# Transformer trunk: FFN, differential and stick-breaking attention, gated delta mixer

A Trainium2 kernel in Tile, and a series of changes to it. Each change is traced through the code, then its result is given.

The kernel keeps the activations feature-major in eight SBUF tiles of 128 by 512 and runs norms, FFN layers, an attention mixer and a gated delta mixer over them. Projections split each fp32 operand into a high and a low F32R part, and `mm3` accumulates three products in a PSUM tile of one 2 KiB bank; tag `mm` has two slots, `pa` and `pb` three each. In the delta mixer, heads go in four pairs, and `blend` merges generators by a time value: a filler of projections advances one step per unit, and the stages in `PLAN` start at given times with given pitches. Tile derives the semaphores and gives each tile a slot of its tag at the first write. Matmuls issued through `Ordered` keep program order, so the order in which `blend` emits them decides which waits can be met.

## The inputs

The reference program's inputs, by name, type and shape:

~~~text
x: float32 [1, 512, 1024]
ffn1_norm: float32 [2, 1024]
ffn1_w_gate: float32 [2, 1024, 2816]
ffn1_w_up: float32 [2, 1024, 2816]
ffn1_w_down: float32 [2, 2816, 1024]
mix_norm: float32 [2, 1024]
att_w_in: float32 [1, 1024, 3072]
diff_lambda: float32 [1, 4, 64]
diff_subln: float32 [1, 128]
att_w_out: float32 [1, 1024, 1024]
gdn_w_in: float32 [1, 1024, 4112]
gdn_conv_w: float32 [1, 4, 3072]
gdn_a_log: float32 [1, 8]
gdn_dt_bias: float32 [1, 8]
gdn_norm: float32 [1, 128]
gdn_w_out: float32 [1, 1024, 1024]
ffn2_norm: float32 [2, 1024]
ffn2_w_gate: float32 [2, 1024, 2816]
ffn2_w_up: float32 [2, 1024, 2816]
ffn2_w_down: float32 [2, 2816, 1024]
final_norm: float32 [1024]
~~~

## The kernel

This version passes the check below. Parts that the changes do not touch are left out, as marked.

~~~python
import math
from contextlib import ExitStack, nullcontext
import concourse.bass as bass
import concourse.tile as tile
from concourse import mybir
from concourse.hw_specs import get_activation_tables
from concourse.masks import make_identity
from concourse._compat import with_exitstack
F32 = mybir.dt.float32
F32R = mybir.dt.float32r
AF = mybir.ActivationFunctionType
ALU = mybir.AluOpType
P = 128
T = 512
D = 1024
KC = D // P
FF = 2816
NF = FF // P
NB = T // P
EPS = 1e-6
NEG = -1e30
EXP_LN_SET = list(get_activation_tables("trn2")).index("natural_log_exp_and_others")
NRAW, NSPL = 3, 3
BASE = 32
BPITCH = BASE * P + BASE
TPITCH = P // BASE * BPITCH
HPITCH = NB * TPITCH
NBLK = NB * P // BASE
ORDER = (3, 2, 1, 0)
W_DIFF, W_SB = 2, 3
PLAN = (
    ("decays", 0, 0, 0), ("prep", 0, 10.5, 3), ("turned", 0, 23.5, 1), ("base", 0, 21.5, .8),
    ("decays", 1, 46.5, 1), ("decays", 2, 50.5, 1), ("decays", 3, 54.5, 1),
    ("prep", 1, 60.5, 3), ("base", 1, 72.5, .8), ("scan", 0, 84.5, 1.7),
    ("turned", 1, 120.5, 1), ("gated", 0, 122.5, 1), ("scan", 1, 124.5, 2),
    ("prep", 2, 126.5, 3), ("base", 2, 138.5, .8),
    ("turned", 2, 164.5, 1), ("gated", 1, 168.5, 1), ("scan", 2, 186.5, 2),
    ("prep", 3, 194.5, 3), ("base", 3, 206.5, .8),
    ("turned", 3, 226.5, 1), ("gated", 2, 241.5, 1), ("scan", 3, 244.5, 1.4), ("gated", 3, 271.5, 1),
)
def interleave(chains, width):
    chains = list(chains)
    live = []
    while chains or live:
        while chains and len(live) < width:
            live.append(chains.pop(0))
        for c in list(live):
            if next(c, live) is live:
                live.remove(c)
def blend(*streams):
    live = [[first, i, pitch, iter(steps)] for i, (steps, first, pitch) in enumerate(streams)]
    while live:
        s = min(live)
        if next(s[3], live) is live:
            live.remove(s)
        else:
            s[0] += s[2]
def side_by_side(*chains):
    live = list(chains)
    while live:
        live = [c for c in live if next(c, live) is not live]
        yield
def in_turn(*chains):
    for c in chains:
        yield from c
class Ordered:
    def __init__(self, tc):
        self.tc, self.engine = tc, tc.nc.tensor
    def matmul(self, *args, **kw):
        return self.tc.keep_in_program_order(self.engine.matmul(*args, **kw))
    def transpose(self, **kw):
        return self.tc.keep_in_program_order(self.engine.transpose(**kw))
class Trunk:
    def __init__(self, ctx, tc):
        self.tc = tc
        self.nc = tc.nc
        self.const = ctx.enter_context(tc.tile_pool(name="const", bufs=1))
        self.xp = ctx.enter_context(tc.tile_pool(name="xp", bufs=1))
        self.wp = ctx.enter_context(tc.tile_pool(name="wp", bufs=4))
        self.np_ = ctx.enter_context(tc.tile_pool(name="np", bufs=2))
        self.ps = ctx.enter_context(tc.tile_pool(name="ps", bufs=2, space=bass.MemoryType.PSUM))
        self.dram = ctx.enter_context(tc.tile_pool(name="dr", bufs=1, space=bass.MemoryType.DRAM))
        self.ahead, self.pending, self.pin = [], [], None
        self.te = self.nc.tensor
        self.x = [self.xp.tile([P, T], F32, name=f"x{c}") for c in range(KC)]
        self.consts()
    def consts(self):
        nc, c = self.nc, self.const
        self.ident = c.tile([P, P], F32, name="ident")
        make_identity(nc, self.ident)
        self.ones = c.tile([P, P], F32, name="ones")
        nc.vector.memset(self.ones, 1.0)
        self.half = {}
        for e in (-0.5, 0.5):
            self.half[e] = c.tile([P, NB], F32, name=f"half{e > 0}")
            nc.vector.memset(self.half[e], e)
    def mm_ps(self):
        return self.ps.tile([P, T], F32, tag="mm", name="mm")
    def a_ps(self):
        return self.ps.tile([P, T], F32, tag="pa", name="pa", bufs=3)
    def b_ps(self):
        return self.ps.tile([P, T], F32, tag="pb", name="pb", bufs=3)
    def load_cols(self, name, srcs, queue):
        nc = self.nc
        n = sum(s.shape[0] for s in srcs)
        raw = self.np_.tile([P, P], F32, tag="colraw", name="colraw")
# ... lines 107 to 112 left out
        t = self.const.tile([P, n], F32, name=name)
        nc.scalar.copy(out=t, in_=ps[:, :n])
        return t
    def rpow(self, out, in_, n, e=-0.5):
        self.nc.gpsimd.tensor_tensor(out, in_, self.half[e][:, :n], op=ALU.pow)
    def panel(self, src, a, b):
# ... lines 119 to 121 left out
        raw = self.wp.tile([P, 1024], F32, tag="raw", name="raw", bufs=NRAW)
        v = raw[:, :a * b].rearrange("p (a b) -> p a b", b=b)
        nc.sync.dma_start(v, src)
        h = self.wp.tile([P, 1024], F32R, tag="wh", name="wh", bufs=NSPL)
        l = self.wp.tile([P, 1024], F32R, tag="wl", name="wl", bufs=NSPL)
# ... lines 127 to 131 left out
    def mm3(self, out, lhs, rhs, start, stop):
        (lh, ll), (rh, rl) = lhs, rhs
        self.te.matmul(out, lhsT=lh, rhs=rh, start=start, stop=False)
        self.te.matmul(out, lhsT=lh, rhs=rl, start=False, stop=False)
        self.te.matmul(out, lhsT=ll, rhs=rh, start=False, stop=stop)
    def exp_ln_tables(self):
        nc = self.nc
        ld = nc.scalar.add_instruction(mybir.InstLoadActFuncSet(
            name=nc.get_next_instruction_name(), act_func_set_id=EXP_LN_SET, ins=[], outs=[]))
        dep = mybir.DependencyInfo(mybir.DependencyClass.NoSync, mybir.DependencyReason.DATA)
        self.tc.add_manual_dep(ld.ins, self.last_act.ins.name, dep, reason="tables")
        return ld, dep
    def fetch_x(self, x, b0, b1):
        for b in range(b0, b1):
            self.last_x = self.nc.sync.dma_start(self.xin[b], x[b * P:(b + 1) * P, :])
    def turn_x(self):
        self.xps = [f() for f in (self.mm_ps, self.mm_ps) + (self.a_ps, self.b_ps) * 3]
        for b in range(NB):
            for c in range(KC):
                self.nc.tensor.transpose(out=self.xps[c][:, b * P:(b + 1) * P],
                                         in_=self.xin[b][:, c * P:(c + 1) * P],
                                         identity=self.ident)
    def ahead_of(self, w):
        self.ahead.append(self.panel(self.rows_half(w, 0, 0), 4, 256))
    def split(self, pool, tagh, tagl, src, gain=None, bufs=None):
        nc = self.nc
        kw = {} if bufs is None else {"bufs": bufs}
        h = pool.tile([P, T], F32R, tag=tagh, name=tagh, **kw)
        l = pool.tile([P, T], F32R, tag=tagl, name=tagl, **kw)
        if gain is None:
            nc.scalar.copy(out=h, in_=src)
            nc.vector.tensor_tensor(l, src, h.bitcast(F32), op=ALU.subtract)
        else:
            nc.scalar.activation(h, src, AF.Copy, scale=gain)
            nc.vector.scalar_tensor_tensor(l, src, gain, h.bitcast(F32), ALU.mult, ALU.subtract)
        return h, l
    def prenorm(self, gain, src=None):
        nc = self.nc
# ... lines 170 to 177 left out
        acc = self.np_.tile([P, T], F32, tag="acc", name="acc", bufs=1)
        nc.scalar.activation(acc, self.x[0], AF.Square)
        for c in range(1, KC):
            sq = self.np_.tile([P, T], F32, tag="sq", name="sq")
            nc.scalar.activation(sq, self.x[c], AF.Square)
            nc.vector.tensor_tensor(acc, acc, sq, op=ALU.add)
        self.pending = [lambda: self.norm_cols(acc), lambda: self.norm_rows()]
    def slot(self):
        if self.pending:
            self.pin = self.pending.pop(0)()
    def placed(self):
        return self.tc.issue_after(self.pin) if self.pin else nullcontext()
    def norm_cols(self, acc):
        nc = self.nc
        ps = self.a_ps()
        for b in range(NB):
            mm = nc.tensor.matmul(ps[:, b:b + 1], lhsT=acc[:, b * P:(b + 1) * P],
                                  rhs=self.ones[:, :1], start=b == 0, stop=b == NB - 1)
            self.tc.keep_in_program_order(mm)
        ms = self.np_.tile([P, NB], F32, tag="ms", name="ms")
        nc.vector.tensor_scalar(ms, ps[:, :NB], 1.0 / D, EPS, ALU.mult, ALU.add)
        self.rt = self.np_.tile([P, NB], F32, tag="rt", name="rt")
        self.rpow(self.rt, ms, NB)
        return mm.ins
    def norm_rows(self):
        nc = self.nc
        ps = self.a_ps()
        dg = self.np_.tile([P, T], F32, tag="sq", name="dg")
        for b in range(NB):
            s = slice(b * P, (b + 1) * P)
            nc.vector.tensor_scalar(dg[:, s], self.ident, self.rt[:, b:b + 1], None, ALU.mult)
            mm = nc.tensor.matmul(ps[:, s], lhsT=self.ones, rhs=dg[:, s],
                                  start=b == 0, stop=b == NB - 1)
            self.tc.keep_in_program_order(mm)
        self.rb = self.np_.tile([P, T], F32, tag="rb", name="rb", bufs=1)
        self.normed = nc.vector.tensor_copy(self.rb, ps).ins
        return mm.ins
    def rows_half(self, w, kh, col):
        return w[kh * 512:(kh + 1) * 512, col:col + 256].rearrange("(k p) c -> p k c", p=P)
    def proj_pair(self, w, col, mk=None):
        ps = []
        for _ in self.proj_steps(ps, w, col, mk):
            pass
        return ps
    def proj_steps(self, ps, w, col, mk=None):
        ps.extend(f() for f in mk or (self.mm_ps, self.mm_ps))
        for kh in range(2):
            h, l = self.panel(self.rows_half(w, kh, col), 4, 256)
            for j in range(2):
                s = slice(j * P, (j + 1) * P)
                for k in range(4):
                    kk = kh * 4 + k
                    with self.placed():
                        self.mm3(ps[j], (h[:, k, s], l[:, k, s]), self.xn[kk],
                                 kk == 0, kk == KC - 1)
                    yield
                if kh + j:
                    self.slot()
        self.pin = None
    def proj_tok(self, w, col):
# ... lines 238 to 249 left out
        return ps
    def add_out(self, *args):
        for _ in self.out_steps(*args):
            pass
    def out_steps(self, parts, w, row0, factor, mk):
        nc = self.nc
        n, grp = len(parts), len(mk)
        kk = 1024 // (grp * P)
        for d0 in range(0, KC, grp):
            ps = [f() for f in mk]
            for f0 in range(0, n, kk):
                m = min(kk, n - f0)
                h, l = self.panel(w[row0 + f0 * P:row0 + (f0 + m) * P, d0 * P:(d0 + grp) * P]
                                  .rearrange("(k p) c -> p k c", p=P), m, grp * P)
                for d in range(grp):
                    s = slice(d * P, (d + 1) * P)
                    for k in range(m):
                        f = f0 + k
                        self.mm3(ps[d], (h[:, k, s], l[:, k, s]), parts[f], f == 0, f == n - 1)
                        if f == n - 1:
                            x = self.x[d0 + d]
                            nc.vector.scalar_tensor_tensor(x, ps[d], factor, x, ALU.mult, ALU.add)
                        yield
    def ffn(self, wg, wu, wd, last=None):
        nc = self.nc
        with ExitStack() as st:
            pool = st.enter_context(self.tc.tile_pool(name="ffn", bufs=2))
            f0 = 0
            for size in (12, 10):
                hid = []
                for f in range(f0, f0 + size, 2):
                    g = self.proj_pair(wg, f * P)
                    u = self.proj_pair(wu, f * P, (self.a_ps, self.b_ps))
                    for j in range(2):
                        gr = pool.tile([P, T], F32, tag="gr", name="gr")
                        nc.vector.tensor_tensor(gr, g[j], self.rb, op=ALU.mult)
                        sg = pool.tile([P, T], F32, tag="sg", name="sg")
                        self.last_act = nc.scalar.activation(sg, gr, AF.Silu)
                        ur = pool.tile([P, T], F32, tag="ur", name="ur")
                        nc.vector.tensor_tensor(ur, u[j], self.rb, op=ALU.mult)
                        hd = pool.tile([P, T], F32, tag="hd", name="hd")
# ... lines 291 to 299 left out
    def to_tokens(self, pool):
        nc = self.nc
        self.xt = []
        for b in range(NB):
            t = pool.tile([P, D], F32, name=f"xt{b}", bufs=1)
# ... lines 305 to 311 left out
            self.xt.append(t)
    def add_tok(self, parts, w, row0, factor, after=None):
        nc = self.nc
        n = len(parts)
# ... lines 316 to 334 left out
    def finish(self, pool, gain, out):
        nc = self.nc
        gb = pool.tile([P, D], F32, name="gfin", bufs=1)
        nc.scalar.dma_start(gb, gain.rearrange("(o d) -> o d", o=1).broadcast_to([P, D]))
        sums = [pool.tile([P, 2], F32, name=f"fss{b}", bufs=1) for b in range(NB)]
        halves = slice(0, T), slice(T, D)
        def step(b, hf):
            x, ss = self.xt[b], sums[b]
            sq = self.np_.tile([P, T], F32, tag="sq", name="sq")
# ... lines 344 to 349 left out
            ms = pool.tile([P, 1], F32, tag="fms", name="fms")
            nc.vector.scalar_tensor_tensor(ms, ss[:, 1:2], 1.0 / D, ss[:, 0:1], ALU.mult, ALU.add)
            r = pool.tile([P, 1], F32, tag="fr", name="fr")
# ... lines 353 to 358 left out
    def even_mixer(self, gain, w_in, lamp, subln, w_out, layer):
# ... lines 360 to 362 left out
        with ExitStack() as st:
            pool = st.enter_context(self.tc.tile_pool(name="att", bufs=2))
            one = st.enter_context(self.tc.tile_pool(name="att1", bufs=1))
            ld, dep = self.exp_ln_tables()
            qp = self.proj_pair(w_in, 0)
            with self.tc.issue_after(self.normed):
                lp = one.tile([P, 256], F32, name="lp")
                nc.scalar.dma_start(lp, lamp.rearrange("a b -> (a b)").rearrange("(o d) -> o d", o=1)
                                    .broadcast_to([P, 256]))
                pr = one.tile([P, 2, 64], F32, name="lpr")
                lpv = lp.rearrange("p (a t d) -> p a t d", a=2, t=2)
                nc.vector.tensor_tensor(pr, lpv[:, :, 0], lpv[:, :, 1], op=ALU.mult)
                ls = one.tile([P, 2], F32, name="ls")
                nc.vector.tensor_reduce(ls, pr, mybir.AxisListType.X, ALU.add)
                le = one.tile([P, 2], F32, name="le")
                ex = nc.scalar.activation(le, ls, AF.Exp)
                self.tc.add_manual_dep(ex.ins, ld.ins.name, dep, reason="tables")
                lam = one.tile([P, 1], F32, name="lam")
                nc.vector.tensor_tensor(lam, le[:, 0:1], le[:, 1:2], op=ALU.subtract)
                nc.vector.tensor_scalar(lam, lam, lam_init, None, ALU.add)
                di = pool.tile([P, T], mybir.dt.int32, tag="s", name="di", bufs=4)
                nc.gpsimd.iota(di, pattern=[[-1, T]], base=384, channel_multiplier=1)
                dist = one.tile([P, T], F32, name="dist")
                nc.vector.tensor_copy(dist, di)
                nc.scalar.activation(dist, dist, AF.Abs)
                chm = one.tile([P, T], F32, name="chm")
                nc.vector.memset(chm, 0.0)
                nc.vector.memset(chm[0:64, 448:512], NEG)
                strict = one.tile([P, T], F32, name="strict")
                nc.gpsimd.memset(strict, 0.0)
                nc.gpsimd.affine_select(out=strict, in_=strict, pattern=[[-1, T]],
                                        compare_op=ALU.is_gt, fill=NEG, base=384, channel_multiplier=1)
                sub8 = one.tile([P, 1], F32, name="sub8")
                nc.vector.tensor_scalar(sub8, subln, 1.0 - lam_init, None, ALU.mult)
            mix = [None] * 8
            for grp in range(4):
                diff = grp < 2
                base = 0 if diff else 1536
                hp = grp % 2
                if grp:
                    qp = self.proj_pair(w_in, base + hp * 256)
                qT, kT = [], []
                for j in range(2):
                    t = pool.tile([P, T], F32, tag="qT", name="qT", bufs=4)
                    nc.vector.scalar_tensor_tensor(t, qp[j], 0.125 if diff else 128 ** -0.5,
                                                   self.rb, ALU.mult, ALU.mult)
                    qT.append(t)
                kp = self.proj_pair(w_in, base + 512 + hp * 256)
                for j in range(2):
                    t = pool.tile([P, T], F32, tag="kT", name="kT", bufs=4)
                    nc.vector.tensor_tensor(t, kp[j], self.rb, op=ALU.mult)
                    kT.append(t)
                vp = self.proj_tok(w_in, base + 1024 + hp * 256)
                v = []
                for b in range(NB):
                    t = one.tile([P, 256], F32, name=f"v{b}", tag=f"v{b}", bufs=2)
                    nc.scalar.activation(t, vp[b // 2][:, (b % 2) * 256:(b % 2 + 1) * 256],
                                         AF.Copy, scale=self.rt[:, b:b + 1])
                    v.append(t)
                hs = [hp * 2 + j for j in range(2)]
                if diff:
                    Hs = [self.diff_head(pool, h) for h in hs]
                    for h, H in zip(hs, Hs):
                        nc.vector.scalar_tensor_tensor(H["bias"], dist, -2.0 ** (-2 * (h + 1)), chm,
                                                       ALU.mult, ALU.add)
                    interleave([self.diff_block(pool, Hs[j], h, i, qT[j], kT[j], v, lam)
                                for i in ORDER for j, h in enumerate(hs)], W_DIFF)
                    for h, H in zip(hs, Hs):
                        mix[h] = self.diff_finish(pool, one, H, h, sub8)
                else:
                    for h in hs:
                        mix[4 + h] = one.tile([P, T], F32, name=f"mf{4 + h}")
                    interleave([self.sb_block(pool, mix[4 + h], h, i, qT[j], kT[j], v, strict)
                                for i in ORDER for j, h in enumerate(hs)], W_SB)
            self.mix_out(mix, w_out)
    def mix_out(self, mix, w_out):
        for a, b in ((0, 6), (6, 8)):
            sp = [self.split(self.xp, f"xnh{h}", f"xnl{h}", mix[h]) for h in range(a, b)]
            self.add_out(sp, w_out, a * P, 1.0, (self.mm_ps, self.mm_ps))
    def diff_head(self, pool, h):
        bias = pool.tile([P, T], F32, tag="bias", name="bias")
        return dict(ss=pool.tile([P, NB], F32, tag="ss", name="ss"), bias=bias,
                    osb=pool.tile([P, T], F32, tag="osb", name="osb"))
    def diff_block(self, pool, H, h, i, qT, kT, v, lam):
# ... lines 447 to 449 left out
        for c in range(2):
            ps = self.b_ps()
            pr = slice(c * 64, (c + 1) * 64)
            nc.tensor.matmul(ps[:, :n], lhsT=qT[pr, i * P:(i + 1) * P], rhs=kT[pr, :n],
                             start=True, stop=True)
            s = pool.tile([P, T], F32, tag="s", name="s", bufs=4)
            nc.vector.tensor_tensor(s[:, :n], ps[:, :n], H["bias"][:, (3 - i) * P:], op=ALU.add)
            ss.append(s)
            yield
        for s in ss:
            mx = pool.tile([P, 1], F32, tag="mx", name="mx", bufs=4)
            nc.vector.tensor_reduce(mx, s[:, :n], mybir.AxisListType.X, ALU.max, negate=True)
            e = pool.tile([P, T], F32, tag="e", name="e", bufs=6)
            sm = pool.tile([P, 1], F32, tag="sm", name="sm", bufs=4)
            nc.scalar.activation(e[:, :n], s[:, :n], AF.Exp, bias=mx, accum_out=sm)
            r = pool.tile([P, 1], F32, tag="rsm", name="rsm", bufs=6)
            nc.vector.reciprocal(r, sm)
# ... lines 467 to 482 left out
        sq = pool.tile([P, P], F32, tag="osq", name="osq")
# ... lines 484 to 486 left out
    def diff_finish(self, pool, one, H, h, sub8):
        nc = self.nc
        osb = H["osb"]
        ms = pool.tile([P, NB], F32, tag="ms", name="ms")
        nc.vector.tensor_scalar(ms, H["ss"], 1.0 / P, EPS, ALU.mult, ALU.add)
        r = pool.tile([P, NB], F32, tag="rms", name="rms")
# ... lines 493 to 498 left out
        mf = one.tile([P, T], F32, name=f"mf{h}")
        nc.scalar.activation(mf, pt, AF.Copy, scale=sub8)
        return mf
    def trans_block(self, pool, a, i):
        nc = self.nc
        n = (i + 1) * P
        pt = self.a_ps()
        for j in range(i + 1):
            s = slice(j * P, (j + 1) * P)
            nc.tensor.transpose(out=pt[:, s], in_=a[:, s], identity=self.ident)
        aT = pool.tile([P, T], F32, tag="aT", name="aT", bufs=3)
        nc.any.tensor_copy(aT[:, :n], pt[:, :n])
        return aT
    def sb_block(self, pool, mf, h, i, qT, kT, v, strict):
# ... lines 513 to 517 left out
        z = pool.tile([P, T], F32, tag="z", name="z", bufs=3)
        nc.vector.tensor_tensor(z[:, :n], ps[:, :n], strict[:, (3 - i) * P:], op=ALU.add)
        e = pool.tile([P, T], F32, tag="e", name="e", bufs=6)
# ... lines 521 to 525 left out
        s = pool.tile([P, T], F32, tag="s", name="s", bufs=4)
        nc.vector.scalar_tensor_tensor(s[:, :n], z[:, :n], 0.0, e[:, :n], ALU.max, ALU.add)
        yield
        r = pool.tile([P, T], F32, tag="r", name="r", bufs=3)
        nc.vector.tensor_tensor_scan(r[:, :n][:, ::-1], self.ones[:, 0:1].broadcast_to([P, n]),
                                     s[:, :n][:, ::-1], 0.0, ALU.mult, ALU.add)
        yield
        nc.vector.tensor_tensor(r[:, :n], z[:, :n], r[:, :n], op=ALU.subtract)
        nc.scalar.activation(r[:, :n], r[:, :n], AF.Exp)
        yield
        aT = self.trans_block(pool, r, i)
        yield
        po = self.a_ps()
        for j in range(i + 1):
            nc.tensor.matmul(po[:, :P], lhsT=v[j][:, h % 2 * P:(h % 2 + 1) * P],
# ... lines 541 to 543 left out
    def odd_mixer(self, gain, w_in, conv, a_log, dt_bias, gnorm, w_out):
        nc = self.nc
        H = 8
        self.prenorm(gain)
        with ExitStack() as st:
            pool = st.enter_context(self.tc.tile_pool(name="gdn", bufs=2))
            one = st.enter_context(self.tc.tile_pool(name="gdn1", bufs=1))
            self.te = Ordered(self.tc)
            n = H // 2
            Ks = [[{}, {}] for _ in range(n)]
            keys, queries, values = (
                lambda p, sec=sec: self.gdn_proj(pool, Ks[p], sec, p, w_in, conv)
                for sec in (1, 0, 2))
            gate = lambda p: self.gdn_gate(pool, Ks[p], p, w_in)
            out = lambda p: self.gdn_out(Ks[p], p, w_out)
            prep = lambda p: side_by_side(*(self.gdn_keys(pool, G, 2 * p + j, K)
                                            for j, K in enumerate(Ks[p])))
            base = lambda p: self.gdn_base(pool, G, Ks[p])
            turned = lambda p: (self.gdn_values(pool, K) for K in Ks[p])
            scan = lambda p: side_by_side(*(self.gdn_head(pool, G, 2 * p + j, K)
                                            for j, K in enumerate(Ks[p])))
            gated = lambda p: (self.gdn_gated(pool, K, gnorm) for K in Ks[p])
            decays = lambda p: self.gdn_decays(pool, one, G, 2 * p, 2 * p + 2)
            G = {}
            blend((keys(0), 0, 1))
            ba = self.gdn_gates(pool, w_in)
            blend((queries(0), 0, 1))
            self.gdn_setup(pool, one, G, ba, a_log, dt_bias)
            filler = in_turn(*(f(p) for f, p in (
                (values, 0), (keys, 1), (queries, 1), (values, 1), (gate, 0), (keys, 2), (queries, 2),
                (values, 2), (gate, 1), (out, 0), (keys, 3), (queries, 3), (values, 3), (gate, 2),
                (out, 1), (gate, 3), (out, 2))))
            stages = dict(decays=decays, prep=prep, base=base, turned=turned, scan=scan, gated=gated)
            blend((filler, 0, 1), *((stages[f](p), first, pitch) for f, p, first, pitch in PLAN))
            self.te = nc.tensor
            blend((out(3), 0, 1))
    def gdn_proj(self, pool, Ks, sec, p, w_in, conv):
        ps = []
        yield from self.proj_steps(ps, w_in, sec * D + p * 256)
        for j, K in enumerate(Ks):
            K["qkv"[sec]] = self.gdn_conv(pool, ps[j], sec, 2 * p + j, conv)
    def gdn_gate(self, pool, Ks, p, w_in):
        nc = self.nc
        ps = []
        yield from self.proj_steps(ps, w_in, 3 * D + p * 256)
        for j, K in enumerate(Ks):
            K["y"] = pool.tile([P, T], F32, tag="gy", name="gy", bufs=2)
            nc.vector.tensor_tensor(K["y"], ps[j], self.rb, op=ALU.mult)
            nc.scalar.activation(K["y"], K["y"], AF.Silu)
    def gdn_out(self, Ks, p, w_out):
        yield from self.out_steps([K["mix"] for K in Ks], w_out, p * 256, 1.0,
                                  (self.mm_ps, self.mm_ps))
    def gdn_gated(self, pool, K, gnorm):
        y = K["y"]
        pm = self.a_ps()
        for b in range(NB):
            s = slice(b * P, (b + 1) * P)
            self.te.transpose(out=pm[:, s], in_=K["on"][:, s], identity=self.ident)
        self.nc.vector.scalar_tensor_tensor(y, pm, gnorm, y, ALU.mult, ALU.mult)
        K["mix"] = self.split(pool, "mixh", "mixl", y, bufs=3)
    def gdn_gates(self, pool, w_in):
        nc = self.nc
        raw = pool.tile([P, KC, 16], F32, tag="lb", name="baw", bufs=1)
        nc.sync.dma_start(raw, w_in[:, 4096:4112].rearrange("(k p) c -> p k c", p=P))
        bh = pool.tile([P, KC, 16], F32R, tag="rr", name="bah", bufs=1)
        bl = pool.tile([P, KC, 16], F32R, tag="tmp", name="bal", bufs=1)
        nc.scalar.copy(out=bh, in_=raw)
        nc.vector.tensor_tensor(bl, raw, bh.bitcast(F32), op=ALU.subtract)
        ps = self.a_ps()
        for k in range(KC):
            self.mm3(ps[:16, :], (bh[:, k], bl[:, k]), self.xn[k], k == 0, k == KC - 1)
        return ps
    def gdn_setup(self, pool, one, G, ba, a_log, dt_bias):
        nc = self.nc
        z = pool.tile([16, T], F32, tag="t", name="gz")
        nc.vector.tensor_tensor(z, ba[:16, :], self.rb[:16, :], op=ALU.mult)
        dtb = one.tile([16, 1], F32, name="dtb")
        nega = one.tile([16, 1], F32, name="nega")
        nc.vector.memset(dtb, 0.0)
        nc.vector.memset(nega, 0.0)
        for t, src in ((dtb, dt_bias), (nega, a_log)):
            self.tc.keep_in_program_order(
                nc.sync.dma_start(t[8:16, :], src.rearrange("(h o) -> h o", o=1)))
        nc.scalar.activation(nega, nega, AF.Exp)
        nc.vector.tensor_scalar(nega, nega, -1.0, None, ALU.mult)
        y = pool.tile([16, T], F32, tag="r", name="gyy", bufs=3)
        nc.vector.tensor_scalar(y, z, dtb, None, ALU.add)
        e = pool.tile([16, T], F32, tag="r", name="ge", bufs=3)
        nc.scalar.activation(e, y, AF.Abs)
        nc.scalar.activation(e, e, AF.Exp, scale=-1.0)
        nc.scalar.activation(e, e, AF.Ln, bias=1.0)
        nc.vector.scalar_tensor_tensor(y, y, 0.0, e, ALU.max, ALU.add)
        nc.vector.tensor_scalar(y, y, nega, None, ALU.mult)
        rm = pool.tile([16, T], F32, tag="on", name="rm")
        nc.vector.memset(rm, 1.0)
        nc.vector.memset(rm.rearrange("p (b c) -> p b c", c=P)[:, :, 0:1], 0.0)
        gc = pool.tile([16, T], F32, tag="on", name="gc")
        nc.vector.tensor_tensor_scan(gc, rm, y, 0.0, ALU.mult, ALU.add)
        nc.scalar.activation(z, z, AF.Tanh, scale=0.5)
        nc.vector.tensor_scalar(z, z, 0.5, 0.5, ALU.mult, ALU.add)
        gd = self.dram.tile([8, T], F32, name="gd")
        nc.scalar.dma_start(gd, gc[8:16, :])
        for nm, src in (("gct", gc), ("bt", z)):
            pt = self.a_ps()
            for b in range(NB):
                self.te.transpose(out=pt[:, b * 16:(b + 1) * 16], in_=src[:, b * P:(b + 1) * P],
                                    identity=self.ident[:16, :16])
            t = one.tile([P, NB, 16], F32, name=nm)
            nc.vector.tensor_copy(t, pt[:, :64].rearrange("p (b h) -> p b h", h=16))
            G[nm] = t
        G["gct"] = gct = G["gct"][:, :, 8:16]
        G["eg"] = one.tile([P, NB, 8], F32, name="eg")
        nc.scalar.activation(G["eg"], gct, AF.Exp)
        G["neg"] = one.tile([P, NB, 8], F32, name="neg")
        nc.vector.tensor_scalar(G["neg"], G["eg"], -1.0, None, ALU.mult)
        low = one.tile([P, P], F32, name="low")
        nc.gpsimd.memset(low, 0.0)
        nc.gpsimd.affine_select(out=low, in_=low, pattern=[[1, P]], compare_op=ALU.is_ge,
                                fill=NEG, base=0, channel_multiplier=-1)
        G["egl"] = one.tile([P, NB, 8], F32, name="egl")
        G["kdc"] = one.tile([P, NB, 8], F32, name="kdc")
        G["du"] = []
        G["gd"], G["low"] = gd, low
        eye = one.tile([P, BASE // 4, BASE], F32, name="eye")
        nc.gpsimd.memset(eye, 0.0)
# ... lines 669 to 672 left out
        z0 = pool.tile([P, T], F32, tag="on", name="z0")
        nc.vector.memset(z0, 0.0)
        G["rd"] = self.dram.tile([2 * HPITCH], F32, name="rd")
        for j in range(2):
            nc.scalar.dma_start(self.rows_of(G["rd"], j), z0.rearrange("p (t s) -> p t s", s=P))
    def gdn_decays(self, pool, one, G, h0, h1):
        nc = self.nc
        S, big, v3, rep = self.gdn_tools(pool)
        gct = G["gct"]
        for h in range(h0, h1):
            gb = big("on")
            nc.sync.dma_start(gb, G["gd"][h:h + 1, :].broadcast_to([P, T]))
            du = one.tile([P, T], F32, name=f"du{h}")
            for b in range(NB):
                self.tc.keep_in_program_order(nc.vector.scalar_tensor_tensor(
                    du[:, S[b]], gb[:, S[b]], gct[:, b, h:h + 1], G["low"],
                    ALU.subtract, ALU.add))
            self.tc.keep_in_program_order(nc.scalar.activation(du, du, AF.Exp))
            G["du"].append(du)
            gl = gb[:, P - 1::P]
            nc.scalar.activation(G["egl"][:, :, h], gl, AF.Exp)
            nc.vector.tensor_tensor(G["kdc"][:, :, h], gl, gct[:, :, h], op=ALU.subtract)
            yield
        nc.scalar.activation(G["kdc"][:, :, h0:h1], G["kdc"][:, :, h0:h1], AF.Exp)
    def rows_of(self, d, j):
        return bass.AP(tensor=d.tensor, offset=d.offset + j * HPITCH,
                       ap=[[P, P], [TPITCH, NB], [1, P]])
    def blocks_of(self, d, first=0, step=1):
        return bass.AP(tensor=d.tensor, offset=d.offset + first * P,
                       ap=[[BPITCH, 2 * NBLK], [step * P, BASE // step], [1, BASE]])
    def gdn_conv(self, pool, ps, sec, h, conv):
        nc = self.nc
        xp = pool.tile([P, T + 3], F32, tag="cx", name="cx")
        nc.vector.memset(xp[:, 0:3], 0.0)
        nc.vector.tensor_tensor(xp[:, 3:], ps, self.rb, op=ALU.mult)
        y = pool.tile([P, T], F32, tag="cy", name="cy")
        w = lambda i: conv[:, i * 24 + sec * 8 + h:i * 24 + sec * 8 + h + 1]
        nc.scalar.activation(y, xp[:, 0:T], AF.Copy, scale=w(0))
        for i in range(1, 4):
            nc.vector.scalar_tensor_tensor(y, xp[:, i:i + T], w(i), y, ALU.mult, ALU.add)
        o = pool.tile([P, T], F32, tag=f"c{sec}", name="c", bufs=(4, 6, 2)[sec])
        nc.scalar.activation(o, y, AF.Silu)
        return o
    def gdn_tools(self, pool):
        S = [slice(b * P, (b + 1) * P) for b in range(NB)]
        big = lambda tag, **kw: pool.tile([P, T], F32, tag=tag, name=tag, **kw)
        v3 = lambda t: t.rearrange("p (b c) -> p b c", c=P)
        rep = lambda t: t.rearrange("p (o c) -> p o c", o=1).broadcast_to([P, NB, P])
        return S, big, v3, rep
    def gdn_keys(self, pool, G, h, K):
        nc = self.nc
        S, big, v3, rep = self.gdn_tools(pool)
        du, kT, qT = G["du"][h], K["k"], K["q"]
        small = lambda tag: pool.tile([P, NB], F32, tag=tag, name=tag, bufs=4)
        pk = self.a_ps()
        for b in range(NB):
            self.te.transpose(out=pk[:, S[b]], in_=kT[:, S[b]], identity=self.ident)
        sk, br, kd = small("sk"), small("br"), small("kd")
        for b in range(NB):
            sq = pool.tile([P, P], F32, tag="gosq", name="gosq", bufs=1)
            nc.scalar.activation(sq, pk[:, S[b]], AF.Square, accum_out=sk[:, b:b + 1])
        nc.vector.tensor_scalar(sk, sk, 1e-6, None, ALU.add)
        nc.vector.reciprocal(br, sk)
        vs = small("vs")
        self.rpow(vs, sk, NB, 0.5)
        nc.vector.tensor_tensor(br, br, G["bt"][:, :, h], op=ALU.mult)
        nc.vector.tensor_tensor(kd, br, G["kdc"][:, :, h], op=ALU.mult)
        K["vs"] = vs
        kdec = big("kdec", bufs=4)
        for b in range(NB):
            nc.scalar.activation(kdec[:, S[b]], pk[:, S[b]], AF.Copy, scale=kd[:, b:b + 1])
        yield
        yield
        pl = self.a_ps()
        for b in range(NB):
            self.te.matmul(pl[:, S[b]], lhsT=kT[:, S[b]], rhs=kT[:, S[b]], start=b == 0, stop=b == 3)
        iu = big("iu", bufs=4)
        K.update(kdec=kdec, iu=iu)
        for b in range(NB):
            nc.vector.scalar_tensor_tensor(iu[:, S[b]], pl[:, S[b]], br[:, b:b + 1],
                                           du[:, S[b]], ALU.mult, ALU.mult)
        yield
        pq = self.a_ps()
        for b in range(NB):
            self.te.matmul(pq[:, S[b]], lhsT=kT[:, S[b]], rhs=qT[:, S[b]], start=b == 0, stop=b == 3)
        aq = du
        for b in range(NB):
            nc.vector.scalar_tensor_tensor(aq[:, S[b]], pq[:, S[b]], br[:, b:b + 1],
                                           du[:, S[b]], ALU.mult, ALU.mult)
        yield
        yield
        pn = self.a_ps()
        for b in range(NB):
            self.te.transpose(out=pn[:, S[b]], in_=qT[:, S[b]], identity=self.ident)
        sn = small("sn")
        for b in range(NB):
            sq = pool.tile([P, P], F32, tag="gosq", name="gosq", bufs=1)
            nc.scalar.activation(sq, pn[:, S[b]], AF.Square, accum_out=sn[:, b:b + 1])
        eq = small("eq")
        nc.vector.tensor_scalar(eq, sn, P * EPS, 1e-6 * P * EPS, ALU.mult, ALU.add)
        K.update(aq=aq, eq=eq)
    def gdn_values(self, pool, K):
        nc = self.nc
        vT = K["v"]
        S, big, v3, rep = self.gdn_tools(pool)
        pv = self.a_ps()
        for b in range(NB):
            self.te.transpose(out=pv[:, S[b]], in_=vT[:, S[b]], identity=self.ident)
        vb = big("vb", bufs=2)
        for b in range(NB):
            nc.scalar.activation(vb[:, S[b]], pv[:, S[b]], AF.Copy, scale=K["vs"][:, b:b + 1])
        K["vb"] = vb
    def gdn_base(self, pool, G, Ks):
        nc = self.nc
        n = BASE
        iud = self.dram.tile([2 * HPITCH], F32, tag="iud", name="iud", bufs=2)
        for j, K in enumerate(Ks):
            nc.scalar.dma_start(self.rows_of(iud, j), K["iu"].rearrange("p (t s) -> p t s", s=P))
        lb = pool.tile([P, n, n], F32, tag="lb", name="lb", bufs=1)
        rr = pool.tile([P, n // 4, n], F32, tag="rr", name="rr", bufs=1)
        tmp = pool.tile([P, 9 * n], F32, tag="tmp", name="tmp", bufs=1)
        quarters = [slice(q * 2 * NBLK, (q + 1) * 2 * NBLK) for q in range(4)]
        for s in quarters:
            nc.scalar.dma_start(lb[s], self.blocks_of(iud))
        nc.scalar.copy(out=rr, in_=G["eye"])
        for j in range(n - 1):
            m, k = n - 1 - j, j // 4 + 1
            sh = [P, k, m]
            p = tmp[:, :k * m].rearrange("p (a b) -> p a b", b=m)
            nc.gpsimd.tensor_tensor(p, rr[:, :k, j:j + 1].broadcast_to(sh),
                                    lb[:, j, j + 1:].rearrange("p (o m) -> p o m", o=1)
                                    .broadcast_to(sh), op=ALU.mult)
            nc.gpsimd.tensor_tensor(rr[:, :k, j + 1:], rr[:, :k, j + 1:], p, op=ALU.subtract)
            yield
        for q, s in enumerate(quarters):
            nc.scalar.dma_start(self.blocks_of(G["rd"], q, 4), rr[s])
        for j, K in enumerate(Ks):
            K["r"] = pool.tile([P, T], F32, tag="r", name="r", bufs=3)
            nc.scalar.dma_start(K["r"].rearrange("p (t s) -> p t s", s=P), self.rows_of(G["rd"], j))
        yield
    def gdn_head(self, pool, G, h, K):
# ... lines 814 to 818 left out
        for m in (32, 64):
# ... lines 820 to 822 left out
            pp = pool.tile([P, NB, m], F32, tag="pp", name="pp")
# ... lines 824 to 851 left out
        ss = pool.tile([P, NB], F32, tag="gss", name="gss")
        for b in range(NB):
# ... lines 854 to 865 left out
            if b < NB - 1:
                pS = self.b_ps()
                self.te.matmul(pS[:, :P], lhsT=kdec[:, S[b]], rhs=vn[:, S[b]], start=True, stop=True)
                state = pool.tile([P, P], F32, tag="state", name="state", bufs=4)
# ... lines 870 to 885 left out
            sq = pool.tile([P, P], F32, tag="gosr", name="gosr", bufs=1)
            nc.scalar.activation(sq, on[:, S[b]], AF.Square, accum_out=ss[:, b:b + 1])
            yield
        a2 = pool.tile([P, NB], F32, tag="a2", name="a2")
        nc.vector.scalar_tensor_tensor(a2, ss, 1.0 / P, K["eq"], ALU.mult, ALU.add)
        rs = pool.tile([P, NB], F32, tag="rs", name="rs")
# ... lines 892 to 896 left out
def trunk_kernel(ctx, tc, x, ffn1_norm, ffn1_w_gate, ffn1_w_up, ffn1_w_down, mix_norm, att_w_in,
# ... lines 898 to 902 left out
    pool = xin.enter_context(tc.tile_pool(name="xin", bufs=1))
    k.xin = [pool.tile([P, D], F32, name=f"xr{b}") for b in range(NB)]
# ... lines 905 to 931 left out
_INS = ['x', 'ffn1_norm', 'ffn1_w_gate', 'ffn1_w_up', 'ffn1_w_down', 'mix_norm', 'att_w_in',
# ... lines 933 to 935 left out
_OUTS = [((1, 512, 1024), 'float32')]
def kernel(**inputs):
# ... lines 938 to 944 left out
    for name in _INS:
        a = _np.ascontiguousarray(inputs[name])
        arrays[f"in_{name}_dram"] = a
        args.append(nc.dram_tensor(f"in_{name}_dram", a.shape, _mybir.dt.from_np(a.dtype), kind="ExternalInput").ap())
    for i, (shape, dtype) in enumerate(_OUTS):
        dt = _mybir.dt.from_np(_np.dtype(dtype))
        args.append(nc.dram_tensor(f"out_{i}_dram", shape, dt, kind="ExternalOutput").ap())
# ... lines 952 to 957 left out
~~~

## The check

Each version is built for the chip and then run in the instruction-level simulator with its race detector on. The run must end, and the outputs must be finite and agree with the reference within bounds. A version can fail by a data race (a PSUM bank conflict among them), a semaphore race, a deadlock, NaN or inf, wrong values, a read of memory that it has not written, or a refusal by the build. The simulator fills memory that was never written with NaN and refuses most reads of bytes that still belong to an earlier tile. Tile gives a tile its slot at its first write; tiles of one tag take their slots in the order in which the code first writes them, while other ready work may be reordered; a deadlock over slots is found when the kernel is built.

## Change 1, to the kernel above

~~~diff
--- before.py
+++ after.py
@@ -28,16 +28,10 @@
 NBLK = NB * P // BASE
 ORDER = (3, 2, 1, 0)
 W_DIFF, W_SB = 2, 3
-PLAN = (
-    ("decays", 0, 0, 0), ("prep", 0, 10.5, 3), ("turned", 0, 23.5, 1), ("base", 0, 21.5, .8),
-    ("decays", 1, 46.5, 1), ("decays", 2, 50.5, 1), ("decays", 3, 54.5, 1),
-    ("prep", 1, 60.5, 3), ("base", 1, 72.5, .8), ("scan", 0, 84.5, 1.7),
-    ("turned", 1, 120.5, 1), ("gated", 0, 122.5, 1), ("scan", 1, 124.5, 2),
-    ("prep", 2, 126.5, 3), ("base", 2, 138.5, .8),
-    ("turned", 2, 164.5, 1), ("gated", 1, 168.5, 1), ("scan", 2, 186.5, 2),
-    ("prep", 3, 194.5, 3), ("base", 3, 206.5, .8),
-    ("turned", 3, 226.5, 1), ("gated", 2, 241.5, 1), ("scan", 3, 244.5, 1.4), ("gated", 3, 271.5, 1),
-)
+A = (10.5, 3, 23.5, 21.5, 36.5, 54.5, 1.7, 58.5, 4, 66.5, 72.5, 72.5)
+B = (1.5, 8.5, 30.5, 2.4, 36.5, 3, 48.5)
+C = (1.5, 4.5, 8.5, 3, 36.5, 3, 48.5)
+E = (1.5, 4.5, 8.5, 1.1)
 def interleave(chains, width):
     chains = list(chains)
     live = []
@@ -564,17 +558,23 @@
                                             for j, K in enumerate(Ks[p])))
             gated = lambda p: (self.gdn_gated(pool, K, gnorm) for K in Ks[p])
             decays = lambda p: self.gdn_decays(pool, one, G, 2 * p, 2 * p + 2)
-            G = {}
             blend((keys(0), 0, 1))
             ba = self.gdn_gates(pool, w_in)
             blend((queries(0), 0, 1))
-            self.gdn_setup(pool, one, G, ba, a_log, dt_bias)
-            filler = in_turn(*(f(p) for f, p in (
-                (values, 0), (keys, 1), (queries, 1), (values, 1), (gate, 0), (keys, 2), (queries, 2),
-                (values, 2), (gate, 1), (out, 0), (keys, 3), (queries, 3), (values, 3), (gate, 2),
-                (out, 1), (gate, 3), (out, 2))))
-            stages = dict(decays=decays, prep=prep, base=base, turned=turned, scan=scan, gated=gated)
-            blend((filler, 0, 1), *((stages[f](p), first, pitch) for f, p, first, pitch in PLAN))
+            G = self.gdn_setup(pool, one, ba, a_log, dt_bias)
+            blend((in_turn(values(0), keys(1), queries(1), values(1), gate(0)), 0, 1),
+                  (decays(0), 0, 0), (prep(0), A[0], A[1]), (turned(0), A[2], 1), (base(0), A[3], .8),
+                  (decays(1), A[4], 1), (scan(0), A[5], A[6]), (prep(1), A[7], A[8]),
+                  (decays(2), A[9], 1), (decays(3), A[10], 1), (base(1), A[11], .8))
+            blend((in_turn(keys(2), queries(2), values(2), gate(1), out(0)), 0, 1),
+                  (turned(1), B[0], 1), (gated(0), B[1], 1),
+                  (scan(1), B[2], B[3]), (prep(2), B[4], B[5]), (base(2), B[6], .8))
+            blend((in_turn(keys(3), queries(3), values(3), gate(2), out(1)), 0, 1),
+                  (turned(2), C[0], 1), (gated(1), C[1], 1),
+                  (scan(2), C[2], C[3]), (prep(3), C[4], C[5]), (base(3), C[6], .8))
+            blend((in_turn(gate(3), out(2)), 0, 1),
+                  (turned(3), E[0], 1), (gated(2), E[1], 1), (scan(3), E[2], E[3]))
+            blend((gated(3), 0, 1))
             self.te = nc.tensor
             blend((out(3), 0, 1))
     def gdn_proj(self, pool, Ks, sec, p, w_in, conv):
@@ -613,8 +613,9 @@
         for k in range(KC):
             self.mm3(ps[:16, :], (bh[:, k], bl[:, k]), self.xn[k], k == 0, k == KC - 1)
         return ps
-    def gdn_setup(self, pool, one, G, ba, a_log, dt_bias):
-        nc = self.nc
+    def gdn_setup(self, pool, one, ba, a_log, dt_bias):
+        nc = self.nc
+        G = {}
         z = pool.tile([16, T], F32, tag="t", name="gz")
         nc.vector.tensor_tensor(z, ba[:16, :], self.rb[:16, :], op=ALU.mult)
         dtb = one.tile([16, 1], F32, name="dtb")
@@ -626,9 +627,9 @@
                 nc.sync.dma_start(t[8:16, :], src.rearrange("(h o) -> h o", o=1)))
         nc.scalar.activation(nega, nega, AF.Exp)
         nc.vector.tensor_scalar(nega, nega, -1.0, None, ALU.mult)
-        y = pool.tile([16, T], F32, tag="r", name="gyy", bufs=3)
+        y = pool.tile([16, T], F32, tag="gb", name="gyy", bufs=2)
         nc.vector.tensor_scalar(y, z, dtb, None, ALU.add)
-        e = pool.tile([16, T], F32, tag="r", name="ge", bufs=3)
+        e = pool.tile([16, T], F32, tag="gb", name="ge", bufs=2)
         nc.scalar.activation(e, y, AF.Abs)
         nc.scalar.activation(e, e, AF.Exp, scale=-1.0)
         nc.scalar.activation(e, e, AF.Ln, bias=1.0)
@@ -675,12 +676,13 @@
         G["rd"] = self.dram.tile([2 * HPITCH], F32, name="rd")
         for j in range(2):
             nc.scalar.dma_start(self.rows_of(G["rd"], j), z0.rearrange("p (t s) -> p t s", s=P))
+        return G
     def gdn_decays(self, pool, one, G, h0, h1):
         nc = self.nc
         S, big, v3, rep = self.gdn_tools(pool)
         gct = G["gct"]
         for h in range(h0, h1):
-            gb = big("on")
+            gb = big("gb", bufs=2)
             nc.sync.dma_start(gb, G["gd"][h:h + 1, :].broadcast_to([P, T]))
             du = one.tile([P, T], F32, name=f"du{h}")
             for b in range(NB):
@@ -710,7 +712,7 @@
         nc.scalar.activation(y, xp[:, 0:T], AF.Copy, scale=w(0))
         for i in range(1, 4):
             nc.vector.scalar_tensor_tensor(y, xp[:, i:i + T], w(i), y, ALU.mult, ALU.add)
-        o = pool.tile([P, T], F32, tag=f"c{sec}", name="c", bufs=(4, 6, 2)[sec])
+        o = pool.tile([P, T], F32, tag=f"c{sec}", name="c", bufs=2 if sec == 2 else 4)
         nc.scalar.activation(o, y, AF.Silu)
         return o
     def gdn_tools(self, pool):
~~~

The change replaces PLAN and its one blend with five blends, has gdn_setup build and return G, moves gyy, ge and gb to a two-slot tag gb, and cuts tag c1 from six slots to four. Two things are to be checked: whether the c1 tiles that keys(2) and keys(3) replace have had their last reads issued by then, and whether each blend issues every stage after its producers.

`gdn_conv` now gives tag `c1` four slots, so `keys(2)` takes over pair 0's slots and `keys(3)` pair 1's. `K["k"]` is a matter for `gdn_keys` and `gdn_head`; the printed `gdn_base`, `gdn_values`, `gdn_gated` and `gdn_out` use other entries. `prep(0)`, `scan(0)` and `prep(1)` stand in the first blend, `scan(1)` in the second. `blend` loops `while live`, so each returns with its streams exhausted; `keys(2)` opens the second blend and `keys(3)` the third. Every wait for a `c1` slot points to work already issued.

In the first blend `iu` comes at 16.5, `base(0)` at 21.5, its `K["r"]` at 21.5 + 31 × .8 = 46.3, and `scan(0)` at 54.5. `queries(1)` ends at 48, before `prep(1)` at 58.5, whose `iu` at 66.5 precedes `base(1)` at 72.5. `turned(0)` at 23.5 follows the `values(0)` convolution at 16. All decays run here, `decays(1)` at 36.5 before `prep(1)`.

In the second and third, the new key and query convolutions land at 16 and 32, `prep` at 36.5, `iu` at 42.5, `base` at 48.5. From the second blend on, each `turned` and `gated` uses the preceding blend's products, each `scan` starts after its `turned`, and each `gated` precedes its `out`. No stage precedes a producer.

Verdict: it passes the check.

Result: the version passed the check.

## Change 2, on top of change 1

~~~diff
--- before.py
+++ after.py
@@ -401,7 +401,8 @@
                     nc.vector.scalar_tensor_tensor(t, qp[j], 0.125 if diff else 128 ** -0.5,
                                                    self.rb, ALU.mult, ALU.mult)
                     qT.append(t)
-                kp = self.proj_pair(w_in, base + 512 + hp * 256)
+                kp = self.proj_pair(w_in, base + 512 + hp * 256,
+                                    None if grp else (self.a_ps, self.b_ps))
                 for j in range(2):
                     t = pool.tile([P, T], F32, tag="kT", name="kT", bufs=4)
                     nc.vector.tensor_tensor(t, kp[j], self.rb, op=ALU.mult)
@@ -430,9 +431,9 @@
                                 for i in ORDER for j, h in enumerate(hs)], W_SB)
             self.mix_out(mix, w_out)
     def mix_out(self, mix, w_out):
-        for a, b in ((0, 6), (6, 8)):
+        for a, b, mk in ((0, 6, (self.mm_ps, self.mm_ps)), (6, 8, (self.a_ps, self.b_ps))):
             sp = [self.split(self.xp, f"xnh{h}", f"xnl{h}", mix[h]) for h in range(a, b)]
-            self.add_out(sp, w_out, a * P, 1.0, (self.mm_ps, self.mm_ps))
+            self.add_out(sp, w_out, a * P, 1.0, mk)
     def diff_head(self, pool, h):
         bias = pool.tile([P, T], F32, tag="bias", name="bias")
         return dict(ss=pool.tile([P, NB], F32, tag="ss", name="ss"), bias=bias,
~~~

The change gives the first group's kp projection in even_mixer, and the second add_out of mix_out, PSUM tiles from a_ps and b_ps instead of mm_ps. Two things are to be checked: whether the pa slots of norm_cols and norm_rows and the pa and pb slots that kp takes are released without waiting on later work, and whether mix_out's last accumulations get pa and pb slots that sb_block has finished with.

In `proj_steps` the test `if kh + j:` calls `slot()` three times per projection, so `norm_cols` and `norm_rows` are both issued inside `qp`, before `kp`. Their `pa` tiles are read by the `tensor_scalar` into `ms` and the copy into `self.rb`, which rest on `acc`, `self.ones`, `self.ident` and `self.rt`, never on `kp`. `kp` takes one `pa` and one `pb` slot of three each, and its reader, the multiply into `kT`, needs only `self.rb` besides. The PSUM page of the Trainium skill confines a starting matmul's clearing to its own 2 KiB bank, and each tile here fills one. The slots come back without any later work.

In the last group `hs` is [2, 3], so parts 6 and 7 are its results. `interleave` loops `while chains or live`, so every `sb_block`, with all its PSUM accesses, is issued before `mix_out`. `out_steps` then opens four `pa`/`pb` pairs. Each tile is read by the update of `x`, and a fourth tile of a tag waits for the update of an earlier one, issued before it. These waits all point backwards.

Verdict: it passes the check.

Result: the version passed the check.

## Change 3, to the kernel above

~~~diff
--- before.py
+++ after.py
@@ -746,7 +746,7 @@
         pl = self.a_ps()
         for b in range(NB):
             self.te.matmul(pl[:, S[b]], lhsT=kT[:, S[b]], rhs=kT[:, S[b]], start=b == 0, stop=b == 3)
-        iu = big("iu", bufs=4)
+        iu = big("iu")
         K.update(kdec=kdec, iu=iu)
         for b in range(NB):
             nc.vector.scalar_tensor_tensor(iu[:, S[b]], pl[:, S[b]], br[:, b:b + 1],
~~~

The change drops bufs=4 from the iu tile in gdn_keys, so tag iu takes the gdn pool's default of two slots. Two things are to be checked: whether every read of a pair's K["iu"], in gdn_base and gdn_head, can finish before the next pair's iu is written, and whether the pl tiles in tag pa can be released without waiting on matmuls later in program order.

The `gdn` pool is opened with `bufs=2`, so pair 0's two `iu` tiles fill the tag. `PLAN` starts `prep` 1 at 60.5 with pitch 3, and `gdn_keys` writes `iu` in its third step, at 66.5. `gdn_base` reads pair 0's `K["iu"]` at 21.5, but `gdn_head` reads it in `scan` 0, from 84.5. Both slots are still held when pair 1's first `iu` write is issued.

At 66.5 two `pl` tiles take two of the three `pa` slots. Their only readers are the `iu` instructions, which are waiting. At 69.5 head 2's `pq` takes the third slot; its reader overwrites `aq = du`, and the waiting `iu` instruction still has to read that `du`, so this slot stays held too. Head 3's `pq` then needs a fourth.

`self.te` is `Ordered`, so `scan` 0's matmuls stay behind head 3's `pq` matmul. The circle is closed: `iu` waits for `gdn_head`, `gdn_head` for the matmul order, that matmul for `pa`, and `pa` for `iu`.

Verdict: it deadlocks.

Result: the version deadlocked.

~~~text
DeadlockException: Deadlock detected!
Tile raw_11473 (needed by I-11474, InstDMACopy from kernel.py::124) is waiting for a slot of tag 'raw' (without tag= or offset=, a tile's tag is its name) of pool 'wp' (bufs=3); all of that tag's slots are held by raw_11181, raw_11297, raw_11381.
Tile iu_10920 (needed by I-10921, InstTensorScalarPtr from kernel.py::752) is waiting for a slot of tag 'iu' (without tag= or offset=, a tile's tag is its name) of pool 'gdn' (bufs=2); all of that tag's slots are held by iu_10380, iu_10390.
Tile wh_11183 (needed by I-11185, InstTensorCopy from kernel.py::128) is waiting for a slot of tag 'wh' (without tag= or offset=, a tile's tag is its name) of pool 'wp' (bufs=3); all of that tag's slots are held by wh_10902, wh_10970, wh_11071.
[cut]
~~~

## Change 4, to the kernel above

~~~diff
--- before.py
+++ after.py
@@ -28,10 +28,11 @@
 NBLK = NB * P // BASE
 ORDER = (3, 2, 1, 0)
 W_DIFF, W_SB = 2, 3
+TANH = ((0, 0), (2, 0), (1, 1))
 PLAN = (
-    ("decays", 0, 0, 0), ("prep", 0, 10.5, 3), ("turned", 0, 23.5, 1), ("base", 0, 21.5, .8),
-    ("decays", 1, 46.5, 1), ("decays", 2, 50.5, 1), ("decays", 3, 54.5, 1),
-    ("prep", 1, 60.5, 3), ("base", 1, 72.5, .8), ("scan", 0, 84.5, 1.7),
+    ("decays", 0, 0, 0), ("prep", 0, 10.5, 3), ("turned", 0, 26.5, 1), ("base", 0, 24.5, .8),
+    ("decays", 1, 26.5, 1), ("decays", 2, 28.5, 1), ("decays", 3, 30.5, 1),
+    ("prep", 1, 60.5, 3), ("base", 1, 75.5, .8), ("scan", 0, 84.5, 1.7),
     ("turned", 1, 120.5, 1), ("gated", 0, 122.5, 1), ("scan", 1, 124.5, 2),
     ("prep", 2, 126.5, 3), ("base", 2, 138.5, .8),
     ("turned", 2, 164.5, 1), ("gated", 1, 168.5, 1), ("scan", 2, 186.5, 2),
@@ -181,7 +182,7 @@
             sq = self.np_.tile([P, T], F32, tag="sq", name="sq")
             nc.scalar.activation(sq, self.x[c], AF.Square)
             nc.vector.tensor_tensor(acc, acc, sq, op=ALU.add)
-        self.pending = [lambda: self.norm_cols(acc), lambda: self.norm_rows()]
+        self.pending = [lambda: None, lambda: self.norm_cols(acc), lambda: self.norm_rows()]
     def slot(self):
         if self.pending:
             self.pin = self.pending.pop(0)()
@@ -407,7 +408,8 @@
                     nc.vector.scalar_tensor_tensor(t, qp[j], 0.125 if diff else 128 ** -0.5,
                                                    self.rb, ALU.mult, ALU.mult)
                     qT.append(t)
-                kp = self.proj_pair(w_in, base + 512 + hp * 256)
+                kp = self.proj_pair(w_in, base + 512 + hp * 256,
+                                    None if grp else (self.a_ps, self.b_ps))
                 for j in range(2):
                     t = pool.tile([P, T], F32, tag="kT", name="kT", bufs=4)
                     nc.vector.tensor_tensor(t, kp[j], self.rb, op=ALU.mult)
@@ -436,9 +438,9 @@
                                 for i in ORDER for j, h in enumerate(hs)], W_SB)
             self.mix_out(mix, w_out)
     def mix_out(self, mix, w_out):
-        for a, b in ((0, 6), (6, 8)):
+        for a, b, mk in ((0, 6, (self.mm_ps, self.mm_ps)), (6, 8, (self.a_ps, self.b_ps))):
             sp = [self.split(self.xp, f"xnh{h}", f"xnl{h}", mix[h]) for h in range(a, b)]
-            self.add_out(sp, w_out, a * P, 1.0, (self.mm_ps, self.mm_ps))
+            self.add_out(sp, w_out, a * P, 1.0, mk)
     def diff_head(self, pool, h):
         bias = pool.tile([P, T], F32, tag="bias", name="bias")
         return dict(ss=pool.tile([P, NB], F32, tag="ss", name="ss"), bias=bias,
@@ -549,13 +551,15 @@
             pool = st.enter_context(self.tc.tile_pool(name="gdn", bufs=2))
             one = st.enter_context(self.tc.tile_pool(name="gdn1", bufs=1))
             self.te = Ordered(self.tc)
+            half = one.tile([P, 96], F32, name="half")
+            nc.vector.tensor_scalar(half, conv, 0.5, None, ALU.mult)
             n = H // 2
             Ks = [[{}, {}] for _ in range(n)]
             keys, queries, values = (
-                lambda p, sec=sec: self.gdn_proj(pool, Ks[p], sec, p, w_in, conv)
+                lambda p, sec=sec: self.gdn_proj(pool, Ks[p], sec, p, w_in, conv, half)
                 for sec in (1, 0, 2))
             gate = lambda p: self.gdn_gate(pool, Ks[p], p, w_in)
-            out = lambda p: self.gdn_out(Ks[p], p, w_out)
+            out = lambda p, mk=(self.mm_ps, self.mm_ps): self.gdn_out(Ks[p], p, w_out, mk)
             prep = lambda p: side_by_side(*(self.gdn_keys(pool, G, 2 * p + j, K)
                                             for j, K in enumerate(Ks[p])))
             base = lambda p: self.gdn_base(pool, G, Ks[p])
@@ -576,12 +580,13 @@
             stages = dict(decays=decays, prep=prep, base=base, turned=turned, scan=scan, gated=gated)
             blend((filler, 0, 1), *((stages[f](p), first, pitch) for f, p, first, pitch in PLAN))
             self.te = nc.tensor
-            blend((out(3), 0, 1))
-    def gdn_proj(self, pool, Ks, sec, p, w_in, conv):
+            blend((out(3, (self.a_ps, self.b_ps)), 0, 1))
+    def gdn_proj(self, pool, Ks, sec, p, w_in, conv, half):
         ps = []
         yield from self.proj_steps(ps, w_in, sec * D + p * 256)
         for j, K in enumerate(Ks):
-            K["qkv"[sec]] = self.gdn_conv(pool, ps[j], sec, 2 * p + j, conv)
+            tanh = (sec, p) in TANH
+            K["qkv"[sec]] = self.gdn_conv(pool, ps[j], sec, 2 * p + j, half if tanh else conv, tanh)
     def gdn_gate(self, pool, Ks, p, w_in):
         nc = self.nc
         ps = []
@@ -590,9 +595,8 @@
             K["y"] = pool.tile([P, T], F32, tag="gy", name="gy", bufs=2)
             nc.vector.tensor_tensor(K["y"], ps[j], self.rb, op=ALU.mult)
             nc.scalar.activation(K["y"], K["y"], AF.Silu)
-    def gdn_out(self, Ks, p, w_out):
-        yield from self.out_steps([K["mix"] for K in Ks], w_out, p * 256, 1.0,
-                                  (self.mm_ps, self.mm_ps))
+    def gdn_out(self, Ks, p, w_out, mk):
+        yield from self.out_steps([K["mix"] for K in Ks], w_out, p * 256, 1.0, mk)
     def gdn_gated(self, pool, K, gnorm):
         y = K["y"]
         pm = self.a_ps()
@@ -684,10 +688,9 @@
             nc.sync.dma_start(gb, G["gd"][h:h + 1, :].broadcast_to([P, T]))
             du = one.tile([P, T], F32, name=f"du{h}")
             for b in range(NB):
-                self.tc.keep_in_program_order(nc.vector.scalar_tensor_tensor(
-                    du[:, S[b]], gb[:, S[b]], gct[:, b, h:h + 1], G["low"],
-                    ALU.subtract, ALU.add))
-            self.tc.keep_in_program_order(nc.scalar.activation(du, du, AF.Exp))
+                nc.vector.scalar_tensor_tensor(du[:, S[b]], gb[:, S[b]], gct[:, b, h:h + 1],
+                                               G["low"], ALU.subtract, ALU.add)
+            nc.scalar.activation(du, du, AF.Exp)
             G["du"].append(du)
             gl = gb[:, P - 1::P]
             nc.scalar.activation(G["egl"][:, :, h], gl, AF.Exp)
@@ -700,7 +703,7 @@
     def blocks_of(self, d, first=0, step=1):
         return bass.AP(tensor=d.tensor, offset=d.offset + first * P,
                        ap=[[BPITCH, 2 * NBLK], [step * P, BASE // step], [1, BASE]])
-    def gdn_conv(self, pool, ps, sec, h, conv):
+    def gdn_conv(self, pool, ps, sec, h, conv, tanh):
         nc = self.nc
         xp = pool.tile([P, T + 3], F32, tag="cx", name="cx")
         nc.vector.memset(xp[:, 0:3], 0.0)
~~~

The change adds TANH and halved convolution weights, passes a tanh flag to gdn_conv, retimes PLAN, delays the norm slots, moves some PSUM tiles to a_ps and b_ps, and unpins gdn_decays. Two things are to be checked: whether gdn_conv still returns Silu of the full convolution when given half, and whether the earlier, unpinned decays get their tag on slots without a circular wait.

For `(sec, p)` in `TANH`, `gdn_proj` passes `half`, which is `conv` times 0.5, and the flag `tanh`. In `gdn_conv` the taps `w(i)` scale every term of `y`, so `y` is exactly half the convolution. The diff alters only the signature; the flag is read by no line, and the tail is still `nc.scalar.activation(o, y, AF.Silu)`. Silu of half the argument is no fixed multiple of Silu: at 4 it gives 1.76 for 3.93, at -4 it gives -0.24 for -0.07. A later norm, which scales a whole vector, cannot undo that. Queries and values of heads 0 and 1 and keys of heads 2 and 3 are wrong.

Decays 1, 2 and 3 now start at 26.5, 28.5 and 30.5, and `G["du"]` is still appended in head order. Each `gb` takes one of two `on` slots and is read by four `du` instructions, the `egl` activation and the `kdc` subtraction, which besides it read only `gct` and `low` and write tiles of the `one` pool. No circular wait arises, so the kernel runs to its end and delivers wrong outputs.

Verdict: it gives wrong values.

Result: the version gave wrong values.

~~~text
output 0 (1, 512, 1024): relative error 2.707e-01 (under 2e-2 is asked for); farthest at (0, 368, 288): -3.2917606830596924 for 18.252470016479492
~~~

## Change 5, to the kernel above

~~~diff
--- before.py
+++ after.py
@@ -684,10 +684,9 @@
             nc.sync.dma_start(gb, G["gd"][h:h + 1, :].broadcast_to([P, T]))
             du = one.tile([P, T], F32, name=f"du{h}")
             for b in range(NB):
-                self.tc.keep_in_program_order(nc.vector.scalar_tensor_tensor(
-                    du[:, S[b]], gb[:, S[b]], gct[:, b, h:h + 1], G["low"],
-                    ALU.subtract, ALU.add))
-            self.tc.keep_in_program_order(nc.scalar.activation(du, du, AF.Exp))
+                nc.vector.scalar_tensor_tensor(du[:, S[b]], gb[:, S[b]], gct[:, b, h:h + 1],
+                                               G["low"], ALU.subtract, ALU.add)
+            nc.scalar.activation(du, du, AF.Exp)
             G["du"].append(du)
             gl = gb[:, P - 1::P]
             nc.scalar.activation(G["egl"][:, :, h], gl, AF.Exp)
@@ -710,7 +709,7 @@
         nc.scalar.activation(y, xp[:, 0:T], AF.Copy, scale=w(0))
         for i in range(1, 4):
             nc.vector.scalar_tensor_tensor(y, xp[:, i:i + T], w(i), y, ALU.mult, ALU.add)
-        o = pool.tile([P, T], F32, tag=f"c{sec}", name="c", bufs=(4, 6, 2)[sec])
+        o = pool.tile([P, T], F32, tag=f"c{sec}", name="c", bufs=2 if sec == 2 else 6)
         nc.scalar.activation(o, y, AF.Silu)
         return o
     def gdn_tools(self, pool):
@@ -746,7 +745,7 @@
         pl = self.a_ps()
         for b in range(NB):
             self.te.matmul(pl[:, S[b]], lhsT=kT[:, S[b]], rhs=kT[:, S[b]], start=b == 0, stop=b == 3)
-        iu = big("iu", bufs=4)
+        iu = big("iu")
         K.update(kdec=kdec, iu=iu)
         for b in range(NB):
             nc.vector.scalar_tensor_tensor(iu[:, S[b]], pl[:, S[b]], br[:, b:b + 1],
~~~

The change removes keep_in_program_order from the du instructions in gdn_decays, raises tag c0 from four slots to six, and lowers tag iu from four slots to two. Two things are to be checked: whether all reads of K["iu"] in gdn_base and gdn_head can finish before the next pair's gdn_keys needs those slots, and whether gdn_decays releases its tag on slots without the pinned order.

With `big("iu")` the tag has the pool's two slots, both taken by pair 0. `gdn_base` reads them at 21.5, while `gdn_head` reads them in `scan` 0, which `PLAN` starts at 84.5. `prep` 1 starts at 60.5 with pitch 3 and reaches its `iu` writes at 66.5, so these must wait for a scan issued later.

The two `pl` tiles of that step keep two of three `pa` slots, since only the waiting `iu` instructions read them. At 69.5 head 2's `pq` keeps the third: its reader writes `aq = du`, which the same `iu` instruction must read first. Head 3's `pq` matmul finds no `pa` slot, and `Ordered` holds all of `scan` 0's matmuls behind it. So `iu` waits for the scan, the scan for that matmul, the matmul for `pa`, and `pa` for `iu`.

In `gdn_decays` each `gb` is read by the four `du` instructions, `egl` and `kdc`, and each `du` is a tile of its own. Unpinned, they still follow their data and free `on`. The two extra `c0` slots cost the 4 KiB that `iu` gives up. The build ends in the `iu` deadlock.

Verdict: it deadlocks.

Result: the version deadlocked.

~~~text
DeadlockException: Deadlock detected!
Tile raw_11473 (needed by I-11474, InstDMACopy from kernel.py::124) is waiting for a slot of tag 'raw' (without tag= or offset=, a tile's tag is its name) of pool 'wp' (bufs=3); all of that tag's slots are held by raw_11181, raw_11297, raw_11381.
Tile iu_10920 (needed by I-10921, InstTensorScalarPtr from kernel.py::751) is waiting for a slot of tag 'iu' (without tag= or offset=, a tile's tag is its name) of pool 'gdn' (bufs=2); all of that tag's slots are held by iu_10380, iu_10390.
Tile wh_11183 (needed by I-11185, InstTensorCopy from kernel.py::128) is waiting for a slot of tag 'wh' (without tag= or offset=, a tile's tag is its name) of pool 'wp' (bufs=3); all of that tag's slots are held by wh_10902, wh_10970, wh_11071.
[cut]
~~~
